# A change to a kernel

A Trainium2 kernel in raw Bass. Each change is traced through the code before it is run; then its result is given, and at the end why.

## The inputs

From the reference program:

~~~python
D_MODEL = 1024
BATCH = 1
SEQ = 256
DEPTH = 2
DEC_BATCH = 8
DEC_SEQ = 1
PAST_LEN = 1024
PAGE_SIZE = 128
N_AB = (DEPTH + 1) // 2
N_C = DEPTH // 2
H_A = 8
DH_A = 64
MOBA_BLOCK = 256
MOBA_TOPK = 3
MOBA_Q_BLOCK = 16
H_B = 8
DK_B = 64
DV_B = 64
RET_CHUNK = 128
H_C = 8
DH_C = D_MODEL // H_C
MLSTM_CHUNK = 128
D_FF = 11 * D_MODEL // 4
CONV_W = 3
ROPE_THETA = 10000.0
EPS = 1e-6
W_A = H_A * DH_A
W_B = H_B * DV_B
W_C = H_C * DH_C
IN_AB = 3 * W_A + 2 * H_B * DK_B + 2 * W_B
IN_C = 4 * W_C + 2 * H_C
AB_SPLITS = (W_A, 2 * W_A, 3 * W_A, 3 * W_A + H_B * DK_B, 3 * W_A + 2 * H_B * DK_B, 3 * W_A + 2 * H_B * DK_B + W_B)
C_SPLITS = (W_C, 2 * W_C, 3 * W_C, 4 * W_C, 4 * W_C + H_C)
F32 = jnp.float32
kernel_name = "moba_retnet_mlstm_convffn_step"
~~~

The reference program's inputs, by name, type and shape:

~~~text
x_prompt: float32 [1, 256, 1024]
x_sample: float32 [8, 1, 1024]
cache_k: float32 [1, 80, 128, 8, 64]
cache_v: float32 [1, 80, 128, 8, 64]
page_table: int32 [8, 8]
state_ret: float32 [1, 8, 8, 64, 64]
state_mlstm_C: float32 [1, 8, 8, 128, 128]
state_mlstm_n: float32 [1, 8, 8, 128]
state_mlstm_m: float32 [1, 8, 8]
state_ffn_conv: float32 [2, 8, 2, 2816]
ab_norm_g: float32 [1, 1024]
ab_w_in: float32 [1, 1024, 3584]
ab_ret_norm_g: float32 [1, 512]
ab_w_out: float32 [1, 1024, 1024]
c_norm_g: float32 [1, 1024]
c_w_in: float32 [1, 1024, 4112]
c_gate_bias: float32 [1, 2, 8]
c_out_norm_g: float32 [1, 1024]
c_w_out: float32 [1, 1024, 1024]
ffn_norm_g: float32 [2, 1024]
ffn_w1: float32 [2, 1024, 2816]
ffn_w3: float32 [2, 1024, 2816]
ffn_conv_w: float32 [2, 3, 2816]
ffn_conv_b: float32 [2, 2816]
ffn_w2: float32 [2, 2816, 1024]
final_norm_g: float32 [1024]
~~~

## The kernel

This version passes the check below. Parts that the changes do not touch are left out, as marked.

~~~python
from contextlib import ExitStack
import concourse.bass as bass
import numpy as np
from concourse import mybir
F32 = mybir.dt.float32
F32R = mybir.dt.float32r
I32 = mybir.dt.int32
ALU = mybir.AluOpType
ACT = mybir.ActivationFunctionType
AX = mybir.AxisListType.X
P = 128
D = 1024
KT = D // P
TP = 256
NB = 8
T = TP + NB
# ... lines 17 to 19 left out
H = 8
DA = 64
# ... lines 22 to 26 left out
EPS = 1e-6
# ... lines 28 to 31 left out
RING = 4
# ... lines 33 to 35 left out
C_ID, C_PERM, C_BONES = 0, 128, 256
C_COS, C_SIN = 384, 384 + T
C_AMASK = C_SIN + T
C_RDIFF = C_AMASK + 384
C_MMASK = C_RDIFF + 384
C_RDEC = C_MMASK + 384
C_GAM = C_RDEC + 16
C_QSEL = C_GAM + 4
# ... lines 44 to 59 stand in the diff
ROPED = list(range(0, 8)) + list(range(12, 20))
JOBS1 = [(n, t, half) for n, t in (("q", 2), ("k", 2), ("v", 2), ("k", 0), ("k", 1), ("v", 0), ("v", 1)) for half in (0, 1)]
CRING = 3
EXP_MAX = 41.0
def jobs_until(u):
    return sum(len(v) for k, v in JOBS_AFTER.items() if k <= u)
# ... lines 66 to 92 left out
def build(nc, consts, x_prompt, x_sample, cache_k, cache_v, page_table, state_ret, state_mlstm_C, state_mlstm_n,
# ... lines 94 to 97 left out
    with ExitStack() as ctx:
        sems = {}
        def sem(name):
            if name not in sems:
                sems[name] = ctx.enter_context(nc.semaphore(name))
            return sems[name]
# ... lines 104 to 111 left out
        raw = [sbuf(ctx, f"w_raw{i}", [P, 8, 256]) for i in range(RING)]
        with ExitStack() as st:
            w_pairs = [sbuf(st, f"v_far{i}", [P, 2, 512]) for i in range(2 * RING)]
        whi = [sbuf(ctx, f"w_hi{i}", [P, 8, P], F32R) for i in range(RING)]
        wlo = [sbuf(ctx, f"w_lo{i}", [P, 8, P], F32R) for i in range(RING)]
# ... lines 117 to 123 left out
        actA = [sbuf(ctx, "actA_hi", [P, KT, T], F32R), sbuf(ctx, "actA_lo", [P, KT, T], F32R)]
        cst = sbuf(ctx, "cst", [P, NCONST])
# ... lines 126 to 131 left out
        rstd = sbuf(ctx, "rstd", [P, T])
        var = sbuf(ctx, "var", [P, T])
        nwt = sbuf(ctx, "nwt", [P, T])
        bank = [ctx.enter_context(nc.psum_tensor(f"bank{i}", [P, 512], F32)) for i in range(8)]
        with ExitStack() as st:
            z0 = sbuf(st, "z0", [P, 28, T])
            tok = {n: sbuf(st, f"tok_{n}", [P, 2, 512]) for n in ("ka", "va", "kb", "vb")}
            tks = {n: sbuf(st, f"tks_{n}", [NB, 512]) for n in ("qa", "ka", "va", "kb", "vb")}
            kv = [sbuf(st, f"kv{i}", [P, 2, 512]) for i in range(4)]
            with ExitStack() as su:
                head_pairs = [sbuf(su, f"v_head{i}", [P, 2, 512]) for i in range(2)]
            smx = [sbuf(st, f"smx{i}", [P, 384]) for i in range(2)]
# ... lines 144 to 148 left out
            s0 = sbuf(st, "s0", [P, 4, NB, DA])
            sm = sbuf(st, "sm", [P, 80])
            pts = sbuf(st, "pts", [P, NPAGE, 64])
            rst = sbuf(st, "rst", [64, 512])
            dgs = sbuf(st, "dgs", [NB, NB, H])
# ... lines 154 to 160 stand in the diff
        prow = [zf[0:32, 8 * T:8 * T + PAST], sqf[0:32, 0:PAST]]
        vdg = [sqf[0:NB, 1024 + 512 * i:1536 + 512 * i].rearrange("p (b e) -> p b e", b=NB) for i in range(2)]
# ... lines 163 to 189 left out
        def as_pair(two_pages):
            return two_pages.rearrange("p (t n) -> p t n", t=2)
# ... lines 192 to 199 stand in the diff
            return 4 + (4 * b + n) % 3
        y_rows = [raw[i][:, 0:4, :].rearrange("p a b -> p (a b)") for i in range(3)]
        x_tok = zf[:, 0:2048].rearrange("p (t n) -> p t n", t=2)
# ... lines 203 to 207 left out
        perm = cst[:, C_PERM:C_PERM + P]
        bones = cst[:, C_BONES:C_BONES + P]
        cos = cst[:, C_COS:C_COS + T]
        sin = cst[:, C_SIN:C_SIN + T]
        eye8 = cst[0:NB, C_ID:C_ID + NB]
        def zt(n, c, a=0, b=T):
            return z0[:, TILE0[n] + c, a:b]
        U_IN0, U_OUT0, U_UP0, U_DN0, U_IN1, U_OUT1, U_UP1, U_DN1, U_END = np.cumsum(
            [0, 28, 8, 44, 32, 34, 8, 44, 32]).tolist()
        E_IN0, E_OUT0, E_UP0, E_DN0, E_IN1, E_OUT1, E_UP1, E_DN1, E_END = np.cumsum(
# ... lines 218 to 224 stand in the diff
            if U_OUT1 <= u < U_OUT1 + 8:
                return u // 2 + (2 if u < U_OUT1 + 4 else -2)
# ... lines 227 to 235 left out
        w_out0 = ab_w_out[0].rearrange("(k p) n -> p k n", p=P)
# ... lines 237 to 243 left out
        def _(sp):
            def load_raw(r, src, i8=0):
                if r >= RING:
                    sp.wait_ge(sem("lo_ready"), 2 * (r - RING) + 2 + i8)
                sp.dma_start(raw[r % RING][:, 0:src.shape[1], :], src).then_inc(sem(f"w_landed{r % RING}"), 16)
            pages = [None]
            def k_pages(j):
                if j % 4 == 0:
                    i = 8 * (j // 4)
                    pages[0] = nc.values_load_multi_w_load_instructions(
                        pg[0:1, i:i + 8], engines=[mybir.EngineType.SP], min_val=0, max_val=NPOOL - 1)[1]
                if j >= KRING:
                    sp.wait_ge(sem("k_reduced"), j - KRING + 1)
                for t in range(2):
                    row = pages[0][2 * (j % 4) + t]
                    sp.dma_start(kv[j % KRING][:, t, :], cache_k[0, bass.ds(row, 1)].rearrange("o p h d -> p (o h d)")
                                 ).then_inc(sem(f"kv_landed{j % KRING}"), 16)
            picked = [None]
            def v_pair(n, s, *freed):
# ... lines 263 to 277 left out
            loaded = 0
# ... lines 279 to 281 left out
            sp.dma_start(cst[:, C_PERM:NCONST], consts[:, C_PERM:NCONST]).then_inc(sem("const_landed"), 16)
            for n in range(1, 14):
                load_raw(n, w_in0[:, :, 256 * n:256 * n + 256])
                if n == 4:
                    sp.wait_ge(sem("pages_landed"), 16)
# ... lines 287 to 325 stand in the diff
            for b in range(NB):
                sp.dma_start(ret_sample[0, b].rearrange("(c q) d e -> (q d) c e", q=2), s0[:, :, b, :]).then_inc(sem("s0_landed"), 16)
# ... lines 328 to 342 left out
            sp.wait_ge(sem("lo_ready"), U_IN1 - 2 * RING + 2)
# ... lines 344 to 369 left out
            sp.wait_ge(sem("lo_ready"), U_OUT1 + 8)
# ... lines 371 to 383 left out
        def _(pool):
# ... lines 385 to 406 left out
            def split_lo(u):
                pool.wait_ge(sem("hi_ready"), u + 1)
                if u == LOOK:
                    pool.wait_ge(sem("lo_ready"), LOOK)
                G.tensor_tensor(wlo[u % RING][:], raw[u // 2 % RING][:, :, first_col(u):first_col(u) + P],
                                whi[u % RING][:].bitcast(F32), ALU.subtract).then_inc(sem("lo_ready"), 1)
            def rope_cos(u):
                r = ROPED.index(u)
                pool.wait_ge(sem("evac"), u + 1)
# ... lines 416 to 422 left out
                pool.wait_ge(sem("sin_prod"), r + 1)
                pool.wait_ge(sem("cos_prod"), r + 1)
                G.tensor_tensor(z0[:, u, :], smx[r % 2][:, 0:T], rmk[r % 2][:, 0:T], ALU.add).then_inc(sem("roped"), 1)
            for u in range(28):
                if u + LOOK < 28:
                    split_lo(u + LOOK)
                if u == 2:
                    pool.wait_ge(sem("ss_done"), 1)
                    G.memset(q2[:].bitcast(F32), 0.0).then_inc(sem("pool_set"), 1)
                if u - 1 in ROPED:
# ... lines 433 to 444 stand in the diff
                                tks["vb"][:, DA * h:DA * h + DA].unsqueeze(1).to_broadcast([NB, NB, DA]),
                                ALU.mult).then_inc(sem("v_diag"), 1)
            pool.wait_ge(sem("gate_act"), 1)
# ... lines 448 to 453 stand in the diff
                for s in range(4):
                    G.memset(ffa[s][:, 0:2], 0.0).then_inc(sem("pool_set"), 1)
# ... lines 456 to 475 left out
            pool.wait_ge(sem("lo_ready"), U_IN1 + 30)
# ... lines 477 to 479 left out
            pool.wait_ge(sem("jobs_out"), len(JOBS) + 6)
# ... lines 481 to 501 left out
            pool.wait_ge(sem("gate_act"), 2)
# ... lines 503 to 506 left out
                    pool.wait_ge(sem("gate_act"), a - 27)
                G.tensor_tensor(z1[:, a:b, :], z1[:, a:b, :], z1[:, a - 8:b - 8, :], ALU.mult).then_inc(sem("mix_gated"), 1)
            for h in range(1, H, 2):
                pool.wait_ge(sem("mix_hi"), H // 2 + h + 2)
                pool.wait_ge(sem("mix_lo"), 5 + h)
                G.tensor_tensor(actA[1][:, h, :], z1[:, 8 + h, :], actA[0][:, h, :].bitcast(F32), ALU.subtract).then_inc(sem("mix_lo"), 1)
            ffn_pool(1, 3)
        @block.scalar
        def _(act):
# ... lines 516 to 531 left out
                    act.wait_ge(sem("mm_done"), u - RING + 1 + i8)
                nk = row_tiles(u)[1]
                A(whi[u % RING][:, 0:nk, :], raw[pair_of(u) % RING][:, 0:nk, first_col(u):first_col(u) + P], ACT.Copy
                  ).then_inc(sem("hi_ready"), 1)
# ... lines 536 to 541 left out
            def rsqrt_seed(name, n, src, tmp, dst):
                act.preload_act_table_set("natural_log_exp_and_others")
                act.wait_ge(sem(f"{name}_var"), n)
                A(tmp, src, ACT.Ln).then_inc(sem("ln_done"), 1)
                lns[0] += 1
                act.wait_ge(sem("ln_done"), lns[0])
                A(dst, tmp, ACT.Exp, scale=-0.5).then_inc(sem(f"{name}_seed"), 1)
# ... lines 549 to 580 left out
                    A(dst, bank[5 + n % 2][0:dst.shape[0], :], ACT.Copy, scale=scale).then_inc(sem("jobs_out"), 1)
            def samp_rows(g, t):
                act.wait_ge(sem("samp_st"), 2 * g + t + 1)
                A(prow[g][:, 512 * t:512 * t + 512], bank[4][0:32, :], ACT.Copy).then_inc(sem("samp_rows"), 1)
            def samp_exp(g):
                act.wait_ge(sem("samp_bias"), g + 1)
                for n in range(NBLK):
                    blk = prow[g][:, MOBA_BLOCK * n:MOBA_BLOCK * n + MOBA_BLOCK]
                    A(blk, blk, ACT.Exp, bias=sm[0:32, 24 + n:25 + n],
                      accum_out=sm[0:32, 32 + n:33 + n]).then_inc(sem("samp_exp"), 1)
                A(sm[0:32, 36:37], sm[0:32, 68:69], ACT.Exp, bias=sm[0:32, 28:29]).then_inc(sem("samp_exp"), 1)
            def samp_pt_out(g):
                act.wait_ge(sem("samp_pt"), g + 1)
                A(pts[:, :, 32 * g:32 * g + 32], bank[4][:, 256:512].rearrange("p (a b) -> p a b", a=NPAGE), ACT.Copy
                  ).then_inc(sem("samp_pt_out"), 1)
            def evac(u):
                act.wait_ge(sem("mm_done"), u + 1)
                A(z0[:, u, :], bank[in0_bank(u)][:, 0:T], ACT.Copy, scale=DA ** -0.5 if u < 4 or 16 <= u < 20 else 1.0
                  ).then_inc(sem("evac"), 1)
            for u in range(U_LATE):
# ... lines 601 to 604 left out
                if u == 0:
# ... lines 606 to 611 left out
                    for l in range(2):
                        act.wait_ge(sem("param_t"), 4 + l)
                        A(convb[l][:].rearrange("p b j f -> p (b j f)"), bank[5 + l][:, 0:352], ACT.Copy).then_inc(sem("param_out"), 1)
                    A(pick3[:], cst[0:64, C_HMASK:C_HMASK + 8], ACT.Copy).then_inc(sem("param_out"), 1)
# ... lines 616 to 623 stand in the diff
                act.dma_start(os_[0].rearrange("b o h d -> (b o) (h d)"), tks[n][:]).then_inc(sem("stored"), 16)
            n_stored += 4
# ... lines 626 to 639 left out
                    act.wait_ge(sem("attn_pv"), h - 1)
                A(ptt[h % 2][:], bank[6][:, 0:384], ACT.Copy).then_inc(sem("attn_pt_out"), 1)
            def attn_out(c):
                act.wait_ge(sem("attn_pv"), 2 * c + 2)
                A(actA[0][:, c, 0:TP], bank[0][:, 0:TP], ACT.Copy).then_inc(sem("attn_hi"), 1)
            def ret_mask(h):
                if h >= 2:
                    act.wait_ge(sem("ret_pv"), h - 1)
                A(rmk[h % 2][:], cst[:, C_RDIFF:C_RDIFF + 384], ACT.Exp, scale=LOG_G[h]).then_inc(sem("ret_mask"), 1)
# ... lines 649 to 716 stand in the diff
                    if n < 7:
                        split_hi(u0 + n + LOOK + 1)
# ... lines 719 to 759 left out
                        act.dma_start(o.rearrange("t (f p) -> t f p", p=P), rows).then_inc(sem("stored"), 16)
# ... lines 761 to 779 left out
            act.wait_ge(sem("stored"), 16 * n_stored)
            act.wait_ge(sem("s0_landed"), 32 * NB)
# ... lines 782 to 807 left out
            act.dma_start(m_prompt[0, 0].rearrange("(h o) -> h o", o=1), g8[:, 2:3]).then_inc(sem("stored"), 16)
# ... lines 809 to 814 left out
                A(dst, bank[4 + n % 4][0:dst.shape[0], :], ACT.Copy).then_inc(sem("jobs_out"), 1)
# ... lines 816 to 823 left out
                    act.wait_ge(sem("jobs_out"), len(JOBS) + 2)
                    A(q3[0:NB, :], ts1["q"][:], ACT.Copy).then_inc(sem("rows_hi"), 1)
                if j == 4:
                    act.wait_ge(sem("jobs_out"), len(JOBS) + 4)
# ... lines 828 to 837 left out
            act.dma_start(m_sample[0], s8[:, 11, :]).then_inc(sem("stored"), 16)
# ... lines 839 to 842 left out
                    act.wait_ge(sem("rows_lo"), 4)
# ... lines 844 to 850 left out
                A(z1[:, h, 0:TP], b[:, 0:TP], ACT.Square).then_inc(sem("head_sq"), 1)
# ... lines 852 to 866 left out
                        A(z1[:, 24:30, :], z1[:, 24:30, :], ACT.Sigmoid).then_inc(sem("gate_act"), 1)
# ... lines 868 to 874 left out
            A(z1[:, 0:8, TP:T], z1[:, 16:24, TP:T], ACT.Square).then_inc(sem("head_sq"), 1)
# ... lines 876 to 878 left out
                A(z1[:, c, :], z1[:, c, :], ACT.Sigmoid).then_inc(sem("gate_act"), 1)
            act.wait_ge(sem("head_out"), 3 * H)
            act.wait_ge(sem("mm_done"), U_OUT1)
            for h in range(H):
                act.wait_ge(sem("ret_mix"), H // 2 + h + 1)
                A(actA[0][:, h, :], z1[:, 8 + h, :], ACT.Copy).then_inc(sem("mix_hi"), 1)
                if h == 2:
                    act.dma_start(C_prompt[0, 0].rearrange("h e d -> e h d"), tk1["k"][:, 0, :].rearrange("p (h d) -> p h d", h=H)
                                  ).then_inc(sem("stored"), 16)
# ... lines 888 to 895 left out
                    act.dma_start(n_prompt[0, 0], R_A[:, 0:DC]).then_inc(sem("stored"), 16)
# ... lines 897 to 899 left out
            act.wait_ge(sem("stored"), 16 * n_stored)
# ... lines 901 to 911 left out
            act.wait_ge(sem("stored"), 16 * n_stored)
            act.wait_ge(sem("row_stored"), 32)
        @block.vector
        def _(dve):
# ... lines 916 to 921 left out
            def split_lo(u, i8=0):
                if u >= U_END:
                    return
                dve.wait_ge(sem("hi_ready"), u + 1 + i8)
                nk = row_tiles(u)[1]
                V.tensor_tensor(wlo[u % RING][:, 0:nk, :], raw[pair_of(u) % RING][:, 0:nk, first_col(u):first_col(u) + P],
                                whi[u % RING][:, 0:nk, :].bitcast(F32), ALU.subtract).then_inc(sem("lo_ready"), 1)
# ... lines 929 to 955 left out
            for rot in (cos, sin):
                step(V.tensor_tensor(rot, rot, rstd[:], ALU.mult))
            def rope_sin(u):
                r = ROPED.index(u)
# ... lines 960 to 966 stand in the diff
                    dve.wait_ge(sem("q_b"), b + 1)
                    dve.wait_ge(sem(f"kv_landed{j % KRING}"), 32 * (j // KRING + 1))
                    V.tensor_tensor(kv[j % KRING][:], kv[j % KRING][:], bank[QUERY_BANK[b]][:, :].unsqueeze(1).to_broadcast([P, 2, 512]),
# ... lines 970 to 973 left out
                                    kv[(j - 1) % KRING][:].rearrange("p t (h d) -> p t h d", h=H), AX, ALU.add).then_inc(sem("k_reduced"), 1)
            def own_scores():
                dve.wait_ge(sem("jobs_out"), JOBS.index(("t", "ka", 2)) + 1)
                step(V.tensor_tensor(prd, tks["qa"][:], tks["ka"][:], ALU.mult))
# ... lines 978 to 980 left out
            def samp_choose(g):
                dve.wait_ge(sem("samp_rows"), 2 * g + 2)
# ... lines 983 to 1002 left out
            def samp_norm(g):
                dve.wait_ge(sem("samp_exp"), 5 * g + 5)
                step(V.tensor_reduce(sm[0:32, 37:38], sm[0:32, 32:37], AX, ALU.add))
                step(V.reciprocal(sm[0:32, 38:39], sm[0:32, 37:38]))
                V.tensor_scalar(sm[0:32, 39:40], sm[0:32, 36:37], sm[0:32, 38:39], None, ALU.mult).then_inc(sem("samp_p"), 1)
                V.tensor_scalar(prow[g], prow[g], sm[0:32, 38:39], None, ALU.mult).then_inc(sem("samp_p"), 1)
            def own_weights(g):
                dve.wait_ge(sem("own_s"), g + 2)
                V.tensor_tensor(dgp[:, 4 * g:4 * g + 4, :], bank[4][0:NB, 0:32].rearrange("p (b h) -> p b h", b=4),
                                eye8[:, 4 * g:4 * g + 4].unsqueeze(2).to_broadcast([NB, 4, H]), ALU.mult).then_inc(sem("own_diag"), 1)
            for u in range(U_LATE):
                if u - 1 in ROPED:
                    rope_sin(u - 1)
# ... lines 1016 to 1033 stand in the diff
                V.tensor_reduce(sm[:, 5 + 2 * s:6 + 2 * s], smx[s][:, 128:384], AX, ALU.max, negate=True).then_inc(sem("attn_nmax"), 1)
            def attn_norm(h):
# ... lines 1036 to 1040 left out
            def attn_lo(c):
                dve.wait_ge(sem("attn_hi"), c + 1)
                V.tensor_tensor(actA[1][:, c, 0:TP], bank[0][:, 0:TP], actA[0][:, c, 0:TP].bitcast(F32),
                                ALU.subtract).then_inc(sem("attn_lo"), 1)
            def ret_weights(h):
# ... lines 1046 to 1093 stand in the diff
            for c in range(4):
                V.scalar_tensor_tensor(z0[:, c, :], z0[:, 24 + c, :], gains[:, G_RET + c:G_RET + c + 1], z0[:, 20 + c, :],
                                       ALU.mult, ALU.mult).then_inc(sem("ret_mix"), 1)
            for c in range(4):
# ... lines 1098 to 1113 stand in the diff
                                ALU.add).then_inc(sem("x_ready"), 1)
            def out_proj(stage, u0, e0, g, dst):
                for n in range(8):
                    split_lo(u0 + n + LOOK)
                    dve.wait_ge(sem("mm_done"), u0 + n + 1)
# ... lines 1119 to 1132 left out
                    dve.wait_ge(sem("mm_done"), u + 1 + i8)
# ... lines 1134 to 1177 left out
                            dve.wait_ge(sem("mm_done"), u_dn + 8 * c + j + 1)
# ... lines 1179 to 1190 left out
                dve.wait_ge(sem("mm_done"), U_IN1 + t + 1)
# ... lines 1192 to 1199 left out
                V.tensor_tensor(dst, ts1[name][:], src.bitcast(F32), ALU.subtract).then_inc(sem("rows_lo"), 1)
            def in1(e, c, scale, i8=0):
                dve.wait_ge(sem("mm_done"), U_IN1 + e + 1 + i8)
# ... lines 1203 to 1311 left out
                dve.wait_ge(sem("mix_hi"), H // 2 + h + 2)
                if h:
                    dve.wait_ge(sem("mix_lo"), 5 + h)
                V.tensor_tensor(actA[1][:, h, :], z1[:, 8 + h, :], actA[0][:, h, :].bitcast(F32), ALU.subtract).then_inc(sem("mix_lo"), 1)
# ... lines 1316 to 1345 left out
        def _(pe):
# ... lines 1347 to 1349 left out
            def claim(b, name, value):
                if b in last_reader:
                    pe.wait_ge(*last_reader[b])
                last_reader[b] = (sem(name), value)
# ... lines 1354 to 1396 left out
            def query(b):
                claim(QUERY_BANK[b], "k_mult", 4 * b + 4)
                if b == 0:
                    pe.wait_ge(sem("rows_lo"), 1)
                    pe.wait_ge(sem("param_out"), 7)
                M(bank[QUERY_BANK[b]][:, :], pick3[:, b:b + 1].to_broadcast([64, P]), q2[:], start=True, stop=True).then_inc(sem("q_b"), 1)
            def samp_st(g, t):
                pe.wait_ge(sem("k_reduced"), 16 * g + 16)
                claim(4, "samp_rows", 2 * g + t + 1)
                for q in range(4):
                    ins = TR(bank[4][0:32, P * q:P * q + P],
                             sc_all[:, 4 * t + q, 4 * g:4 * g + 4, :].rearrange("p b h -> p (b h)"), ident)
                ins.then_inc(sem("samp_st"), 1)
            def own_column():
                claim(4, "own_diag", 2)
                pe.wait_ge(sem("own_diag"), 1)
                for g in range(2):
# ... lines 1414 to 1433 stand in the diff
            def v_round(n):
                g, i = n // 4, n % 4
                pe.wait_ge(sem("samp_pt_out"), g + 1)
                pe.wait_ge(sem(f"v_landed{n}"), 128)
                for t in range(2):
                    for s in range(4):
                        b, page = 4 * g + s, 2 * i + t
                        ins = M(v_out(g, s), pts[:, page, 8 * b:8 * b + 8], v_home[n][s][:, t, :], start=False, stop=page == NPAGE - 1)
                        if t:
                            ins.then_inc(sem("v_used"), 1)
            def in0_unit(u):
                claim(in0_bank(u), "evac", u + 1)
                unit(u, in0_bank(u), actA, ready=("norm_lo", 0) if u == 0 else None)
            for u in range(U_LATE):
                in0_unit(u)
                if u == 0:
# ... lines 1450 to 1458 left out
                    for l in range(2):
                        claim(5 + l, "param_out", 5 + l)
                        for q in range(4):
                            ins = TR(bank[5 + l][:, 88 * q:88 * q + 88], cb_rows[l][:, q, :], ident[0:88, 0:88])
# ... lines 1463 to 1471 stand in the diff
                    for t in range(2):
                        M(bank[6][:, t:t + 1], rstd[0:1, P * t:P * t + P], ones[0:1, 0:1], start=True, stop=True)
                    M(bank[6][0:NB, 2:3], rstd[0:1, TP:T], ones[0:1, 0:1], start=True, stop=True).then_inc(sem("param_t"), 1)
                for n in range(jobs_until(u - 1), jobs_until(u)):
# ... lines 1476 to 1489 stand in the diff
                for t in range(3):
                    ins = TR(bank[6][:, P * t:P * t + P], smx[h % 2][:, P * t:P * t + P], ident)
# ... lines 1492 to 1496 left out
            def attn_pv(h):
                c, r = h // 2, 64 * (h % 2)
                if h % 2 == 0:
                    claim(0, "attn_lo", c + 1)
                pe.wait_ge(sem("attn_pt_out"), h + 1)
                v = tok["va"]
                causal_pv(bank[0][r:r + 64, :], v[:, 0, DA * h:DA * h + DA], v[:, 1, DA * h:DA * h + DA], ptt[h % 2]
                          ).then_inc(sem("attn_pv"), 1)
# ... lines 1505 to 1510 left out
            def ret_pv(h):
# ... lines 1512 to 1514 left out
                pe.wait_ge(sem("ret_masked"), h + 1)
                v = tok["vb"]
# ... lines 1517 to 1608 stand in the diff
                for n in range(8):
                    b = (e0 + n) % RING
# ... lines 1611 to 1839 left out
~~~

## The check

Each version is built for the chip and then run in the instruction-level simulator with its race detector on. The run must end, and the outputs must be finite and agree with the reference within bounds. A version can fail by a data race, a semaphore race, a deadlock, NaN or inf, wrong values, a read of memory that it has not written, or a refusal by the build. The simulator fills memory that was never written with NaN and refuses most reads of bytes that still belong to an earlier tile.

## Change 1, to the kernel above

~~~diff
--- before.py
+++ after.py
@@ -44,16 +44,18 @@
 C_HMASK = C_QSEL + 4
 NCONST = C_HMASK + 8
 G_AB, G_RET, G_C, G_OUT, G_FFN, G_FIN = 0, 8, 12, 20, 28, 44
-JOBS_AFTER = {5: [("t", "qa", 2)], 10: [("t", "ka", 0), ("t", "ka", 1), ("t", "ka", 2)],
-              13: [("t", "va", 0), ("t", "va", 1), ("t", "va", 2)], 21: [("t", "kb", 0), ("t", "kb", 1), ("t", "kb", 2)],
-              24: [("t", "vb", 0), ("t", "vb", 1), ("t", "vb", 2)]}
+JOBS_AFTER = {5: [("t", "qa", 2)], 10: [("t", "ka", 0), ("t", "ka", 1)], 11: [("t", "ka", 2)],
+              13: [("t", "va", 0), ("t", "va", 1)], 14: [("t", "va", 2)], 21: [("t", "kb", 0), ("t", "kb", 1)],
+              22: [("t", "kb", 2)], 24: [("t", "vb", 0), ("t", "vb", 1)], 25: [("t", "vb", 2)]}
 JOBS = [j for u in sorted(JOBS_AFTER) for j in JOBS_AFTER[u]]
-QUERY_AFTER = {6: 0, 9: 1, 12: 2, 16: 3, 20: 4, 21: 5}
-QUERY_BANK = (3, 7, 3, 7, 3, 7, 4, 7)
+QUERY_AFTER = {6 + 2 * b: b for b in range(8)}
+QUERY_BANK = (3, 7) * 4
+ROPE_BANK = (4, 2)
+SQ_BANK = (2, 5, 1, 6)
 KRING = 6
 KPAIRS = 32
-K_FROM = [0] * 8 + [1, 2, 3, 5, 6, 7, 9, 10, 11, 12, 13, 14, 15, 16, 19, 21, 22]
-K_LOADED = {4: 6, 10: 7, 11: 9, 12: 12, 13: 15}
+K_FROM = [0] * 8 + [2, 4, 6, 8, 10, 12, 14, 15, 17, 19, 20, 22, 24, 26, 28, 30, 33]
+K_LOADED = {6: 6, 9: 8, 10: 12, 11: 16, 12: 19, 13: 23}
 U_LATE = 24
 MIX_BANK = (4, 6, 7, 0, 1, 5, 4, 6)
 TILE0 = {"qa": 0, "ka": 4, "va": 8, "qb": 12, "kb": 16, "vb": 20, "gb": 24}
@@ -154,7 +156,7 @@
             dgp = sbuf(st, "dgp", [NB, NB, H])
             pg = sbuf(st, "pg", [1, NB * NPAGE], I32)
         zf = z0[:, :, :].rearrange("p a b -> p (a b)")
-        kdec = zf[:, 4 * T:4 * T + 1024].rearrange("p (t n) -> p t n", t=2)
+        kdec = tok["kb"]
         ovv = tok["kb"]
         prd = rst[0:NB, :]
         sqf = sq[:, :, :].rearrange("p a b -> p (a b)")
@@ -192,8 +194,8 @@
         raw_pairs = [as_pair(raw[r][:, 4 * i:4 * i + 4, :].rearrange("p a b -> p (a b)")) for r in (2, 3, 0, 1) for i in range(2)]
         act_pairs = [as_pair(a[:, 4 * T:4 * T + 1024]) for a in far]
         misc_pairs = act_pairs + [tok["ka"], as_pair(zf[:, 20 * T:20 * T + 1024])]
-        v_home = [raw_pairs[0:4], raw_pairs[4:8], w_pairs[0:4], w_pairs[4:8], kv[0:4], misc_pairs,
-                  head_pairs + [tok["va"], as_pair(zf[:, 16 * T:16 * T + 1024])], kv[0:4]]
+        v_home = [raw_pairs[0:4], raw_pairs[4:8], kv[0:4], w_pairs[0:4], w_pairs[4:8], misc_pairs, kv[0:4],
+                  head_pairs + [tok["va"], as_pair(zf[:, 16 * T:16 * T + 1024])]]
         ww = [cst[:, C_AMASK:C_AMASK + 384], cst[:, C_RDIFF:C_RDIFF + 384]]
         R_I, R_F, R_D, R_T, R_B, R_A, R_M, R_E = (sq[0:H, n, :] for n in range(8))
         def seq_bank(b, n):
@@ -218,7 +220,7 @@
             [0, 28, 8, 44, 8, 34, 8, 44, 8]).tolist()
         y_bank = {(0, 0): 4, (0, 1): (E_DN1 + 4) % RING, (1, 0): 5, (1, 1): 6, (2, 0): (E_DN1 + 5) % RING, (2, 1): (E_DN1 + 6) % RING}
         def in0_bank(u):
-            return u % 3 if u < U_LATE else (u - U_LATE) % 2
+            return u % 2
         def first_col(u):
             return H if u == U_IN1 + 1 else P * (u % 2)
         def pair_of(u):
@@ -287,39 +289,37 @@
                 for j in range(loaded, K_LOADED.get(n, loaded)):
                     k_pages(j)
                 loaded = K_LOADED.get(n, loaded)
-            for r, upto in enumerate((20, 23, 26, 29)):
+            for r, upto in enumerate((27, 30, 32, 32)):
                 for j in range(loaded, upto):
                     k_pages(j)
                 loaded = upto
                 for s in range(2 * (r % 2), 2 * (r % 2) + 2):
                     v_pair(r // 2, s, ("lo_ready", 22 + 2 * r))
-            for j in range(loaded, KPAIRS):
-                k_pages(j)
-            for s in range(4):
-                v_pair(2, s, ("mm_done", 25 + s))
-            for s in range(4):
-                v_pair(3, s)
-            for s in range(4):
-                v_pair(4, s, ("k_reduced", 31 + s if s < 2 else 25 + s))
-            v_pair(5, 0)
-            v_pair(5, 1)
-            v_pair(5, 2, ("stored", 64))
-            v_pair(5, 3)
-            def out0_raw(n, used):
-                sp.wait_ge(sem("v_used"), used)
-                load_raw(U_OUT0 // 2 + n, w_out0[:, :, 256 * n:256 * n + 256])
             sp.wait_ge(sem("k_reduced"), KPAIRS)
             for b in range(NB):
                 sp.dma_start(s0[:, :, b, :], state_ret[0, b].rearrange("(c q) d e -> (q d) c e", q=2)
                              ).then_inc(sem("s0_landed"), 16)
+            for s in range(4):
+                v_pair(2, s)
+            for s in range(4):
+                v_pair(3, s, ("mm_done", 25 + s))
+            for s in range(4):
+                v_pair(4, s)
+            v_pair(5, 0)
+            v_pair(5, 1)
+            v_pair(5, 2, ("stored", 64))
+            v_pair(5, 3, ("jobs_out", len(JOBS)))
+            def out0_raw(n, used):
+                sp.wait_ge(sem("v_used"), used)
+                load_raw(U_OUT0 // 2 + n, w_out0[:, :, 256 * n:256 * n + 256])
             out0_raw(0, 2)
-            v_pair(6, 0, ("attn_pv", H), ("ret_pv", H))
-            v_pair(6, 1)
-            v_pair(6, 2)
-            v_pair(6, 3)
             for s in range(4):
-                v_pair(7, s, ("v_used", 17 + s))
+                v_pair(6, s, ("v_used", 9 + s))
             out0_raw(1, 4)
+            v_pair(7, 0, ("attn_pv", H), ("ret_pv", H))
+            v_pair(7, 1)
+            v_pair(7, 2)
+            v_pair(7, 3)
             out0_raw(2, 6)
             out0_raw(3, 8)
             sp.wait_ge(sem("s_new"), 4)
@@ -433,12 +433,13 @@
                     rope_add(u - 1)
                 if u in ROPED:
                     rope_cos(u)
-            pool.wait_ge(sem("evac"), 28)
-            G.tensor_tensor(z0[:, 24:28, :], z0[:, 24:28, :], rstd[:].unsqueeze(1).to_broadcast([P, 4, T]), ALU.mult
-                            ).then_inc(sem("mix_gated"), 1)
             pool.wait_ge(sem("jobs_out"), len(JOBS))
             pool.wait_ge(sem("q_b"), NB)
             for h in range(H):
+                if h == 2:
+                    pool.wait_ge(sem("evac"), 28)
+                    G.tensor_tensor(z0[:, 24:28, :], z0[:, 24:28, :], rstd[:].unsqueeze(1).to_broadcast([P, 4, T]), ALU.mult
+                                    ).then_inc(sem("mix_gated"), 1)
                 if h >= 2:
                     pool.wait_ge(sem("kv_outer"), h - 1)
                 G.tensor_tensor(vdg[h % 2], eye8.unsqueeze(2).to_broadcast([NB, NB, DA]),
@@ -448,6 +449,11 @@
             pool.wait_ge(sem("ob_prompt"), 4)
             pool.wait_ge(sem("ob_sample"), 2)
             G.tensor_tensor(z0[:, 24:28, :], z0[:, 24:28, :], z0[:, 8:12, :], ALU.mult).then_inc(sem("mix_gated"), 1)
+            pool.wait_ge(sem("v_used"), 20)
+            for n in range(2):
+                pool.wait_ge(sem("hi_ready"), U_OUT0 + n + 1)
+                G.tensor_tensor(wlo[(U_OUT0 + n) % RING][:], raw[(U_OUT0 + n) // 2 % RING][:, :, P * n:P * n + P],
+                                whi[(U_OUT0 + n) % RING][:].bitcast(F32), ALU.subtract).then_inc(sem("lo_ready"), 1)
             def ffn_pool(l, stage):
                 add_squares(stage)
                 pool.wait_ge(sem("x_ready"), 8 * (stage + 1))
@@ -616,8 +622,8 @@
                 if u == 4:
                     act.wait_ge(sem("param_t"), 6)
                     A(rcol[:, 0:3], bank[6][:, 0:3], ACT.Copy).then_inc(sem("param_out"), 1)
-                if u == 23:
-                    samp_rows(0, 0)
+                if u in (20, 21):
+                    samp_rows(0, u - 20)
             act.wait_ge(sem("jobs_out"), len(JOBS) - 3)
             for n, op, os_ in (("ka", k_prompt, k_sample), ("va", v_prompt, v_sample)):
                 act.dma_start(op[0, 0].rearrange("(t p) h d -> p t (h d)", p=P), tok[n][:]).then_inc(sem("stored"), 16)
@@ -649,68 +655,68 @@
             def ob_out(c):
                 act.wait_ge(sem("ret_pv"), 2 * c + 2)
                 A(z0[:, 8 + c, 0:TP], bank[1][:, 0:TP], ACT.Copy).then_inc(sem("ob_prompt"), 1)
-            samp_rows(0, 1)
+            samp_exp(0)
             act.wait_ge(sem("roped"), 16)
             for h in range(H):
                 attn_exp(h)
                 if h == 0:
                     evac(24)
                     evict_jobs(jobs_until(23), jobs_until(24))
+                    samp_rows(1, 0)
                 if h >= 1:
                     attn_scale(h - 1)
                 if h >= 2:
                     attn_pt(h - 2)
                 if h == 1:
-                    samp_exp(0)
                     evac(25)
+                    evict_jobs(jobs_until(24), jobs_until(25))
+                    samp_pt_out(0)
                 if h == 2:
+                    samp_rows(1, 1)
                     evac(26)
                 if h >= 1:
                     ret_mask(h - 1)
                 if h == 2:
                     evac(27)
-                if h == 4:
-                    samp_pt_out(0)
+                if h == 3:
+                    samp_exp(1)
                 if h >= 3 and h % 2:
                     attn_out((h - 3) // 2)
                 if h >= 4 and h % 2 == 0:
                     ob_out((h - 4) // 2)
                 if h == 6:
-                    samp_rows(1, 0)
-                if h == 7:
-                    samp_rows(1, 1)
+                    samp_pt_out(1)
             attn_scale(H - 1)
             attn_pt(H - 2)
             ret_mask(H - 1)
+            act.wait_ge(sem("mix_gated"), 1)
+            A(z0[:, 24:28, :], z0[:, 24:28, :], ACT.Silu).then_inc(sem("gate_act"), 1)
             ob_out(2)
             attn_pt(H - 1)
-            samp_exp(1)
+            ob_out(3)
+            act.wait_ge(sem("ob_sample"), 2)
+            act.wait_ge(sem("ob_prompt"), 4)
+            A(z0[:, 0:4, :], z0[:, 8:12, :], ACT.Square).then_inc(sem("head_sq"), 1)
             attn_out(3)
-            ob_out(3)
-            act.wait_ge(sem("ret_state"), 1)
-            A(rst[:], bank[3][0:64, :], ACT.Copy).then_inc(sem("ob_prompt"), 1)
-            samp_pt_out(1)
-            act.wait_ge(sem("ob_prompt"), 5)
-            act.wait_ge(sem("stored"), 16 * n_stored)
-            act.dma_start(ret_prompt[0, 0].rearrange("h d e -> d h e"), rst[:].rearrange("p (h e) -> p h e", h=H)
-                          ).then_inc(sem("stored"), 16)
-            n_stored += 1
-            act.wait_ge(sem("mix_gated"), 1)
-            A(z0[:, 24:28, :], z0[:, 24:28, :], ACT.Silu).then_inc(sem("gate_act"), 1)
-            act.wait_ge(sem("ob_sample"), 2)
-            A(z0[:, 0:4, :], z0[:, 8:12, :], ACT.Square).then_inc(sem("head_sq"), 1)
-            rsqrt_seed("ret", 4, z0[:, 4:8, :], z0[:, 12:16, :], z0[:, 20:24, :])
             act.wait_ge(sem("v_used"), 16)
             for n in range(2):
+                split_hi(U_OUT0 + n)
+            rsqrt_seed("ret", 4, z0[:, 4:8, :], z0[:, 12:16, :], z0[:, 20:24, :])
+            for n in (2, 3):
                 split_hi(U_OUT0 + n)
             act.wait_ge(sem("v_used"), 24)
             for c in range(4):
                 act.wait_ge(sem("ret_mix"), c + 1)
                 A(actA[0][:, 4 + c, :], z0[:, c, :], ACT.Copy).then_inc(sem("mix_hi"), 1)
             act.wait_ge(sem("samp_o"), 1)
-            A(actA[0][:, 0:4, TP:T], bank[5][:, 0:32].rearrange("p (c b) -> p c b", c=4), ACT.Copy).then_inc(sem("mix_hi"), 1)
-            for n in (2, 3):
-                split_hi(U_OUT0 + n)
+            A(actA[0][:, 0:4, TP:T], bank[4][:, 0:32].rearrange("p (c b) -> p c b", c=4), ACT.Copy).then_inc(sem("mix_hi"), 1)
+            act.wait_ge(sem("ret_state"), 1)
+            A(rst[:], bank[0][0:64, :], ACT.Copy).then_inc(sem("ob_prompt"), 1)
+            act.wait_ge(sem("ob_prompt"), 5)
+            act.wait_ge(sem("stored"), 16 * n_stored)
+            act.dma_start(ret_prompt[0, 0].rearrange("h d e -> d h e"), rst[:].rearrange("p (h e) -> p h e", h=H)
+                          ).then_inc(sem("stored"), 16)
+            n_stored += 1
             act.wait_ge(sem("stored"), 16 * n_stored)
             def out_inputs(stage, u0, g):
                 for n in range(8):
@@ -960,7 +966,7 @@
                 dve.wait_ge(sem("swapped"), r + 1)
                 if r >= 2:
                     dve.wait_ge(sem("roped"), r - 1)
-                V.tensor_tensor(smx[r % 2][:, 0:T], bank[4][:, 0:T], sin, ALU.mult).then_inc(sem("sin_prod"), 1)
+                V.tensor_tensor(smx[r % 2][:, 0:T], bank[ROPE_BANK[r % 2]][:, 0:T], sin, ALU.mult).then_inc(sem("sin_prod"), 1)
             def k_step(j):
                 if j < KPAIRS:
                     b = j // 4
@@ -1016,18 +1022,21 @@
                 if u == 6:
                     dve.wait_ge(sem("rows_hi"), 1)
                     dve.wait_ge(sem("jobs_out"), 1)
-                    V.tensor_tensor(q2[32:32 + NB, :], tks["qa"][:], q2[0:NB, :].bitcast(F32), ALU.subtract).then_inc(sem("rows_lo"), 1)
+                    V.tensor_tensor(q2[32:32 + NB, :], bank[5][0:NB, :], q2[0:NB, :].bitcast(F32), ALU.subtract).then_inc(sem("rows_lo"), 1)
                 if u == 12:
                     own_scores()
+                if u == 22:
+                    samp_choose(0)
                 for j in range(K_FROM[u], K_FROM[u + 1]):
                     k_step(j)
+            samp_norm(0)
             dve.wait_ge(sem("roped"), 16)
             def attn_max(h):
                 s = h % 2
                 dve.wait_ge(sem("attn_s"), h + 1)
                 if h >= 2:
                     dve.wait_ge(sem("attn_pt"), h - 1)
-                V.tensor_tensor(smx[s][:], bank[2 + h % 2][:, 0:384], cst[:, C_AMASK:C_AMASK + 384], ALU.add
+                V.tensor_tensor(smx[s][:], bank[2][:, 0:384], cst[:, C_AMASK:C_AMASK + 384], ALU.add
                                 ).then_inc(sem("attn_masked"), 1)
                 dve.wait_ge(sem("attn_masked"), h + 1)
                 V.tensor_reduce(sm[:, 4 + 2 * s:5 + 2 * s], smx[s][:, 0:128], AX, ALU.max, negate=True)
@@ -1046,48 +1055,47 @@
                 dve.wait_ge(sem("ret_s"), h + 1)
                 dve.wait_ge(sem("ret_mask"), h + 1)
                 V.tensor_tensor(rmk[h % 2][:], bank[5][:, 0:384], rmk[h % 2][:], ALU.mult).then_inc(sem("ret_masked"), 1)
+            def state_new(c):
+                dve.wait_ge(sem("kv_outer"), 2 * c + 2)
+                if c == 0:
+                    dve.wait_ge(sem("s0_landed"), 16 * NB)
+                s0c = s0[:, c, :, :].rearrange("p b e -> p (b e)")
+                V.scalar_tensor_tensor(s0c, s0c, cst[:, C_GAM + c:C_GAM + c + 1], bank[3][:, :], ALU.mult, ALU.add
+                                       ).then_inc(sem("s_new"), 1)
             for h in range(H):
                 attn_max(h)
-                if h == 0:
-                    samp_choose(0)
                 if h >= 1:
                     attn_norm(h - 1)
-                if h == 2:
-                    samp_norm(0)
-                for j in range(22 + 2 * h, min(24 + 2 * h, KPAIRS + 1)):
-                    k_step(j)
+                if h == 1:
+                    own_weights(0)
                 if h >= 2:
                     ret_weights(h - 2)
+                if h == 2:
+                    samp_choose(1)
+                if 3 <= h < 7:
+                    state_new(h - 3)
                 if h == 4:
-                    own_weights(0)
+                    samp_norm(1)
+                if h == 5:
+                    for t in range(2):
+                        V.tensor_tensor(kdec[:, t, :].rearrange("p (h d) -> p h d", h=H), tok["kb"][:, t, :].rearrange("p (h d) -> p h d", h=H),
+                                        cst[:, C_RDEC + 8 * t:C_RDEC + 8 * t + 8].unsqueeze(2).to_broadcast([P, H, DA]),
+                                        ALU.mult).then_inc(sem("ret_masked"), 1)
+                if h == 6:
+                    own_weights(1)
                 if h >= 3 and h % 2:
                     attn_lo((h - 3) // 2)
             attn_norm(H - 1)
-            samp_choose(1)
             ret_weights(H - 2)
             ret_weights(H - 1)
-            attn_lo(3)
-            for t in range(2):
-                V.tensor_tensor(kdec[:, t, :].rearrange("p (h d) -> p h d", h=H), tok["kb"][:, t, :].rearrange("p (h d) -> p h d", h=H),
-                                cst[:, C_RDEC + 8 * t:C_RDEC + 8 * t + 8].unsqueeze(2).to_broadcast([P, H, DA]),
-                                ALU.mult).then_inc(sem("ret_masked"), 1)
-            samp_norm(1)
-            def state_new(c):
-                dve.wait_ge(sem("kv_outer"), 2 * c + 2)
-                s0c = s0[:, c, :, :].rearrange("p b e -> p (b e)")
-                V.scalar_tensor_tensor(s0c, s0c, cst[:, C_GAM + c:C_GAM + c + 1], bank[c][:, :], ALU.mult, ALU.add
-                                       ).then_inc(sem("s_new"), 1)
-            own_weights(1)
-            dve.wait_ge(sem("s0_landed"), 16 * NB)
-            for c in range(4):
-                state_new(c)
             dve.wait_ge(sem("ret_o"), 2)
             for q in range(2):
                 V.tensor_copy(z0[64 * q:64 * q + 64, 8:12, TP:T],
-                              bank[q][64 * q:64 * q + 64, 0:32].rearrange("p (c b) -> p c b", c=4)).then_inc(sem("ob_sample"), 1)
+                              bank[4][64 * q:64 * q + 64, 0:32].rearrange("p (c b) -> p c b", c=4)).then_inc(sem("ob_sample"), 1)
+            attn_lo(3)
             for c in range(4):
                 dve.wait_ge(sem("ret_ss"), c + 1)
-                V.tensor_scalar(z0[:, 4 + c, :], bank[c][:, 0:T], 1.0 / DA, EPS, ALU.mult, ALU.add).then_inc(sem("ret_var"), 1)
+                V.tensor_scalar(z0[:, 4 + c, :], bank[SQ_BANK[c]][:, 0:T], 1.0 / DA, EPS, ALU.mult, ALU.add).then_inc(sem("ret_var"), 1)
             dve.wait_ge(sem("ret_var"), 4)
             newton("ret", 1, z0[:, 4:8, :], z0[:, 0:4, :], z0[:, 20:24, :])
             dve.wait_ge(sem("mix_gated"), 2)
@@ -1098,16 +1106,14 @@
                 dve.wait_ge(sem("mix_hi"), c + 1)
                 V.tensor_tensor(actA[1][:, 4 + c, :], z0[:, c, :], actA[0][:, 4 + c, :].bitcast(F32), ALU.subtract
                                 ).then_inc(sem("mix_lo"), 1)
-            dve.wait_ge(sem("lo_ready"), U_OUT0)
-            for n in range(2):
-                split_lo(U_OUT0 + n)
             dve.wait_ge(sem("v_used"), 32)
             for t in range(2):
-                V.tensor_tensor(ovv[:, t, :].rearrange("p (h d) -> p h d", h=H), bank[7 - t][:, :].rearrange("p (h d) -> p h d", h=H),
+                V.tensor_tensor(ovv[:, t, :].rearrange("p (h d) -> p h d", h=H), bank[(7, 3)[t]][:, :].rearrange("p (h d) -> p h d", h=H),
                                 cst[:, C_HMASK:C_HMASK + 8].unsqueeze(2).to_broadcast([P, H, DA]), ALU.mult).then_inc(sem("samp_own"), 1)
             dve.wait_ge(sem("mix_hi"), 5)
-            V.tensor_tensor(actA[1][:, 0:4, TP:T], bank[5][:, 0:32].rearrange("p (c b) -> p c b", c=4),
+            V.tensor_tensor(actA[1][:, 0:4, TP:T], bank[4][:, 0:32].rearrange("p (c b) -> p c b", c=4),
                             actA[0][:, 0:4, TP:T].bitcast(F32), ALU.subtract).then_inc(sem("mix_lo"), 1)
+            dve.wait_ge(sem("lo_ready"), U_OUT0 + 2)
             split_lo(U_OUT0 + 2)
             def residual(stage, e, d, g, dst, i=0):
                 V.tensor_tensor(x[:, bass.ds(d + i, 1), :], x[:, bass.ds(d + i, 1), :], bank[e % RING][:, 0:T].unsqueeze(1),
@@ -1414,20 +1420,21 @@
                     ins = M(bank[4][0:32, g:g + 1], dgs[:, 4 * g:4 * g + 4, :].rearrange("p b h -> p (b h)"), ones[0:NB, 0:1],
                             start=True, stop=True)
                 ins.then_inc(sem("own_s"), 1)
-            def samp_turn(g):
+            def own_turn(g):
                 claim(4, "own_diag", g + 3)
                 pe.wait_ge(sem("samp_p"), 2 * g + 1)
                 M(bank[4][0:NB, 0:32], sm[0:32, 39:40].to_broadcast([32, NB]), ident[0:32, 0:32], start=True, stop=True
                   ).then_inc(sem("own_s"), 1)
+            def samp_turn(g):
                 claim(4, "samp_pt_out", g + 1)
                 pe.wait_ge(sem("samp_p"), 2 * g + 2)
                 for page in range(NPAGE):
                     ins = TR(bank[4][:, 256 + 32 * page:288 + 32 * page], prow[g][:, P * page:P * page + P], ident[0:32, 0:32])
                 ins.then_inc(sem("samp_pt"), 1)
             def v_out(g, s):
-                return bank[7 - g][32 * s:32 * s + H, :]
+                return bank[(7, 3)[g]][32 * s:32 * s + H, :]
             def v_own(g):
-                claim(7 - g, "samp_own", g + 1)
+                claim((7, 3)[g], "samp_own", g + 1)
                 pe.wait_ge(sem("own_diag"), g + 3)
                 for s in range(4):
                     M(v_out(g, s), dgp[:, 4 * g + s, :], tks["va"][:], start=True, stop=False)
@@ -1463,9 +1470,9 @@
                         ins.then_inc(sem("param_t"), 1)
                 if u - 1 in ROPED:
                     r = ROPED.index(u - 1)
-                    claim(4, "sin_prod", r + 1)
+                    claim(ROPE_BANK[r % 2], "sin_prod", r + 1)
                     pe.wait_ge(sem("evac"), u)
-                    M(bank[4][:, 0:T], perm, z0[:, u - 1, :], start=True, stop=True).then_inc(sem("swapped"), 1)
+                    M(bank[ROPE_BANK[r % 2]][:, 0:T], perm, z0[:, u - 1, :], start=True, stop=True).then_inc(sem("swapped"), 1)
                 if u == 4:
                     claim(6, "param_out", 8)
                     pe.wait_ge(sem("dve_step"), 5)
@@ -1476,14 +1483,16 @@
                     job(n)
                 if u in QUERY_AFTER:
                     query(QUERY_AFTER[u])
-                if u >= 22:
-                    samp_st(0, u - 22)
+                if u in (20, 21):
+                    samp_st(0, u - 20)
+                if u == 22:
+                    own_column()
             def attn_s(h):
                 c, r = h // 2, 64 * (h % 2)
-                claim(2 + h % 2, "attn_masked", h + 1)
+                claim(2, "attn_masked", h + 1)
                 q, k = z0[r:r + 64, c, :], z0[r:r + 64, 4 + c, :]
-                M(bank[2 + h % 2][:, 0:128], q[:, 0:128], k[:, 0:128], start=True, stop=True)
-                M(bank[2 + h % 2][:, 128:384], q[:, 128:256], k[:, 0:256], start=True, stop=True).then_inc(sem("attn_s"), 1)
+                M(bank[2][:, 0:128], q[:, 0:128], k[:, 0:128], start=True, stop=True)
+                M(bank[2][:, 128:384], q[:, 128:256], k[:, 0:256], start=True, stop=True).then_inc(sem("attn_s"), 1)
             def attn_p(h):
                 claim(6, "attn_pt_out", h + 1)
                 pe.wait_ge(sem("attn_p"), 2 * h + 2)
@@ -1517,92 +1526,93 @@
                 causal_pv(bank[1][r:r + 64, :], v[:, 0, DA * h:DA * h + DA], v[:, 1, DA * h:DA * h + DA], rmk[h % 2]
                           ).then_inc(sem("ret_pv"), 1)
             def ret_state():
-                claim(3, "ob_prompt", 5)
+                claim(0, "ob_prompt", 5)
                 pe.wait_ge(sem("ret_masked"), H + 2)
                 for h in range(H):
                     for t in range(2):
-                        ins = M(bank[3][0:64, DA * h:DA * h + DA], kdec[:, t, DA * h:DA * h + DA],
+                        ins = M(bank[0][0:64, DA * h:DA * h + DA], kdec[:, t, DA * h:DA * h + DA],
                                 tok["vb"][:, t, DA * h:DA * h + DA], start=t == 0, stop=t == 1)
                 ins.then_inc(sem("ret_state"), 1)
             def state_update(h):
                 c, r = h // 2, 64 * (h % 2)
                 if h % 2 == 0:
-                    claim(c, "s_new", c + 1)
+                    claim(3, "s_new", c + 1)
                 pe.wait_ge(sem("v_diag"), h + 1)
-                M(bank[c][r:r + 64, :], tks["kb"][:, DA * h:DA * h + DA], vdg[h % 2].rearrange("p b e -> p (b e)"),
+                M(bank[3][r:r + 64, :], tks["kb"][:, DA * h:DA * h + DA], vdg[h % 2].rearrange("p b e -> p (b e)"),
                   start=True, stop=True).then_inc(sem("kv_outer"), 1)
             def ret_o(q, c):
                 if c == 0:
                     pe.wait_ge(sem("s_new"), 4)
-                    claim(q, "ob_sample", q + 1)
+                    if q == 0:
+                        claim(4, "ob_sample", 2)
                 r = slice(64 * q, 64 * q + 64)
                 for b in range(NB):
-                    ins = M(bank[q][r, 8 * c + b:8 * c + b + 1], s0[r, c, b, :], zt("qb", c)[r, TP + b:TP + b + 1],
+                    ins = M(bank[4][r, 8 * c + b:8 * c + b + 1], s0[r, c, b, :], zt("qb", c)[r, TP + b:TP + b + 1],
                             start=True, stop=True)
                 if c == 3:
                     ins.then_inc(sem("ret_o"), 1)
             def ret_squares(c):
                 pe.wait_ge(sem("head_sq"), 1)
-                claim(c, "ret_var", c + 1)
-                M(bank[c][:, 0:T], bones, z0[:, c, :], start=True, stop=True).then_inc(sem("ret_ss"), 1)
+                claim(SQ_BANK[c], "ret_var", c + 1)
+                M(bank[SQ_BANK[c]][:, 0:T], bones, z0[:, c, :], start=True, stop=True).then_inc(sem("ret_ss"), 1)
             attn_s(0)
-            attn_s(1)
             in0_unit(24)
-            own_column()
             for n in range(jobs_until(23), jobs_until(24)):
                 job(n)
-            query(6)
+            samp_st(1, 0)
+            attn_s(1)
             for h in range(1, H + 1):
+                if h == 1:
+                    own_turn(0)
                 if h >= 3:
                     ret_pv(h - 3)
                 attn_p(h - 1)
                 if h + 1 < H:
                     attn_s(h + 1)
+                if h == 1:
+                    in0_unit(25)
+                    for n in range(jobs_until(24), jobs_until(25)):
+                        job(n)
+                    samp_turn(0)
                 if h == 2:
                     in0_unit(26)
-                    query(7)
                     pe.wait_ge(sem("jobs_out"), len(JOBS))
                 if h >= 2:
                     attn_pv(h - 2)
                 ret_s(h - 1)
                 if h == 1:
-                    in0_unit(25)
+                    samp_st(1, 1)
                 if h == 2:
                     in0_unit(27)
-                if h == 4:
-                    samp_turn(0)
+                if 2 <= h < 6:
+                    state_update(2 * h - 4)
+                    state_update(2 * h - 3)
                 if h == 5:
+                    own_turn(1)
+                if h == 6:
+                    samp_turn(1)
+                if h == 3:
                     v_own(0)
-                if h >= 5:
-                    v_round(h - 5)
-                if h >= 6 and h < 8:
-                    samp_st(1, h - 6)
-            attn_pv(H - 1)
+                if h == 7:
+                    v_own(1)
+                if h >= 3:
+                    v_round(h - 3)
+                if h >= 7:
+                    for c in range(4):
+                        ret_o(h - 7, c)
             ret_pv(H - 2)
             ret_pv(H - 1)
-            ret_state()
-            pe.wait_ge(sem("attn_lo"), 4)
-            pe.wait_ge(sem("ob_prompt"), 4)
-            for h in range(4):
-                state_update(h)
-            samp_turn(1)
-            for h in range(4, 8):
-                state_update(h)
-            v_own(1)
-            v_round(4)
-            for q in range(2):
-                for c in range(4):
-                    ret_o(q, c)
-            v_round(5)
+            attn_pv(H - 1)
             for c in range(4):
                 ret_squares(c)
             v_round(6)
+            ret_state()
             v_round(7)
-            claim(5, "mix_lo", 5)
+            claim(4, "mix_lo", 5)
             pe.wait_ge(sem("samp_own"), 2)
             for t in range(2):
                 for c in range(4):
-                    ins = M(bank[5][:, 8 * c + 4 * t:8 * c + 4 * t + 4], ovv[:, t, P * c:P * c + P],
+                    ins = M(bank[4][:, 8 * c + 4 * t:8 * c + 4 * t + 4], ovv[:, t, P * c:P * c + P],
                             cst[:, C_QSEL:C_QSEL + 4], start=True, stop=True)
             ins.then_inc(sem("samp_o"), 1)
             def out_proj(stage, u0, e0, ready=None):
~~~

### Trace

1. Hunks in order.
- Constants: sample-row jobs move one unit later; eight queries at u = 6, 8, …, 20 on banks 3 and 7; new `ROPE_BANK`, `SQ_BANK`; new K schedule.
- `kdec` becomes `tok["kb"]` itself, no longer `zf` columns.
- `v_home` is permuted; `in0_bank` is `u % 2`.
- SP: K loads, state loads and `v_pair` are reordered.
- Pool: the gate multiply moves to h == 2; Pool takes over low halves of two out-projection units.
- ACT: `samp_rows`, `samp_exp`, `samp_pt_out`, Silu, Square and the `ret_prompt` store move.
- DVE: rope banks, `q2` from bank 5, `samp_choose` earlier, `attn_max` on bank 2 only, `state_new` and the `kdec` multiplies inside the head loop, sample output in bank 4.
- PE: `own_turn` is split from `samp_turn`; `state_update`, `v_round`, `ret_o` move into the head loop; `ret_state` uses bank 0.

2. Queries against K steps. `QUERY_AFTER` gives b at u = 6 + 2b. K_FROM[8..] is 2, 4, 6, 8, …, so j = 0, 1 run at u = 7 (query 0 at u = 6), j = 4 at u = 9 (query 1 at u = 8), and j = 28 at u = 21 (query 7 at u = 20). Each wait for `q_b` b + 1 is on a query that PE issues no later. K_FROM[24] = 33 covers `k_reduced` 32.

3. `q2` low half now reads bank 5, where job 0 left its rows. Can a later job overwrite bank 5 first? The next bank-5 job is n = 2, at u = 10; PE's `query(0)` at u = 6 waits `rows_lo` 1, which the DVE read raises. Ordered.

4. Bank 4 early. Rope r = 14 uses bank 4 at u = 19; `samp_st(0, 0)` at u = 20 goes through `claim`, which waits the last `sin_prod`. Then `samp_st(0, 1)`, `own_column`, `samp_st(1, 0)`, `own_turn(0)`, `samp_turn(0)` and `samp_st(1, 1)` each claim in turn. `samp_rows(1, 0)` sits at ACT h == 0, `own_weights(0)` at DVE h == 1, `samp_pt_out(0)` at ACT h == 1. Each PE claim is served by work those engines reach without needing the later PE step; no cycle shows.

5. `prow[0]` is z0 tiles 8 to 11. `samp_rows(0, ·)` fills it at u = 20, 21, after the `va` jobs of u = 13, 14. `ob_out(0)` overwrites tile 8 at ACT h = 4 after `ret_pv` 2; `samp_turn(0)` reads `prow[0]` at PE h = 1, before `ret_pv(1)`. In-order TensorE completion closes it.

6. V homes. Round 2 and round 6 share `kv[0:4]`; `v_pair(6, s, ("v_used", 9 + s))` waits the round-2 use of slot s. Round 5's last pair lies in z0 20 to 23, which `rsqrt_seed("ret", …)` later writes; the seed waits `ret_var` 4, hence `ret_ss`, issued by `ret_squares` after `v_round(5)` at PE h = 8. Closed.

7. `lo_ready`: Pool raises the two extra counts after `hi_ready`, and DVE waits `U_OUT0 + 2` before its own `split_lo(U_OUT0 + 2)`. Single order.

8. `kdec = tok["kb"]` in place. Does anyone need the undecayed rows? The printed stores take `ka` and `va`; the state product takes `kdec`. `ovv` shares the memory, but DVE writes it after `v_used` 32, raised by `v_round(7)`, which follows `ret_state()` on PE. Data lifetime closes.

9. The count of `ret_masked` is another matter. DVE raises it in `ret_weights(h)` and, twice, in the `kdec` multiplies. Before, all eight `ret_weights` came first, so count h + 1 meant head h. Now by hand:
- DVE h = 2: `ret_weights(0)`, count 1; h = 3: 2; h = 4: 3.
- h = 5: `ret_weights(3)`, count 4; then the `kdec` pair, counts 5 and 6.
- h = 6: `ret_weights(4)`, count 7; h = 7: `ret_weights(5)`, count 8; afterwards 9 and 10.
The reader is outside every hunk: `pe.wait_ge(sem("ret_masked"), h + 1)` in `ret_pv`. `ret_pv(4)` waits 5 and `ret_pv(5)` waits 6, both met by the `kdec` pair. `ret_pv(6)` waits 7, met by `ret_weights(4)`, and `ret_pv(7)` waits 8, met by `ret_weights(5)`. Only `ret_state`'s H + 2 = 10 still means what it says.

10. Does something else order these? For `ret_pv(4)` at PE h = 7: `samp_turn(1)` at PE h = 6 claims bank 4 after `own_turn(1)` and so waits `own_diag` 4, from `own_weights(1)`, which DVE issues after `ret_weights(4)` in h = 6. That one is saved by accident.
For `ret_pv(5)`, first in PE h = 8: `ret_weights(5)` is in DVE h = 7, after `attn_max(7)` and `attn_norm(6)`. Besides `ret_masked` itself, PE h = 7 waits on `ob_prompt` 2, `attn_p` 14 (fed through `attn_norm(6)`, before `ret_weights(5)`), `attn_pt_out`, `own_diag` 4, `s_new` 4 (`state_new(3)`, DVE h = 6), `samp_pt_out` 2 and `v_landed4` 128. None follows `ret_weights(5)`. `attn_lo` 3, which does follow it, is claimed by `attn_pv(6)`, after `ret_pv(5)` in h = 8.

11. So PE may read `rmk[1]` for head 5 while DVE's `V.tensor_tensor(rmk[h % 2][:], bank[5][:, 0:384], rmk[h % 2][:], ALU.mult)` writes it, or before. The left-out lines of `ret_pv` come before its wait; the printed accumulator bank there is 1, drained by ACT's `ob_out`, which does not wait for DVE. `ret_s`'s claim of bank 5 is left out, so whether it is weakened too stays undecided. For the tail: `ret_pv(6)` and `ret_pv(7)` follow `attn_pv(6)`, whose `attn_lo` 3 does not cover `ret_weights(6)` or `ret_weights(7)`, both after DVE h = 7. Those pairs are bare as well.

12. Is it a semaphore race? All `ret_masked` increments come from DVE in its own queue order, so the counter's history is fixed; the wait is simply too low. The Trainium skill's overview says engines run in parallel and synchronize only through semaphores, and that unsynced access to the same memory is a hazard.

13. Weighing: no earlier certain deadlock or build refusal appears; shapes and banks stay legal. The missing order exists on every schedule, which a race detector reports whatever the timing. Wrong retention output for heads 5 to 7 could follow, but behind the race. The forecast is a data race on `rmk` between `ret_weights` and `ret_pv`, caused by the moved `kdec` increments.

Verdict before the run: it fails with a data race (chance of passing: 4 in 100).

### Result

The version failed with a data race.

~~~text
PsumBankConflict: PSUM bank conflict (core 0): PE WRITE(bank5) and the earlier DVE READ(bank5) both use PSUM bank 5, partitions 0-31, and nothing orders them: the earlier instruction is DVE instruction #190 and engine PE is only synchronized with DVE instructions through #189.
Prior Instruction I-4603 : DVE TensorTensor wait:S[ret_mask]>=5 out=[dt.float32@rmk0_set:[[384, 128], [1, 384]]] in=[dt.float32@bank5_set:[[512, 128], [1, 384]], dt.float32@rmk0_set:[[384, 128], [1, 384]]] op=AluOpType.mult  update:S[ret_masked]++1
Current Instruction I-7112 :  PE Matmult wait:S[ret_masked]>=5 out=[dt.float32@bank5_set:[[512, 128], [1, 256]]] in=[dt.float32@z0_set+476784:[[7392, 64], [1, 256]], dt.float32@z0_set+477840:[[7392, 64], [1, 128]]] start_tensor_calc=True stop_tensor_calc=True tile_size=(64, 128) tile_position=(64, 0) 
~~~

## Trying a fix

Steps 9 and 11 found it: the `kdec` pair lifts `ret_masked` to 5 and 6 early. The message's `ret_masked` >= 5 is likely `ret_s(5)` claiming bank 5; the unordered reader, waiting `ret_mask` >= 5, is `ret_weights(4)`. A separate `kdec_ready` restores both waits and keeps the early multiplies.

~~~diff
--- before.py
+++ after.py
@@ -1081,5 +1081,5 @@
                         V.tensor_tensor(kdec[:, t, :].rearrange("p (h d) -> p h d", h=H), tok["kb"][:, t, :].rearrange("p (h d) -> p h d", h=H),
                                         cst[:, C_RDEC + 8 * t:C_RDEC + 8 * t + 8].unsqueeze(2).to_broadcast([P, H, DA]),
-                                        ALU.mult).then_inc(sem("ret_masked"), 1)
+                                        ALU.mult).then_inc(sem("kdec_ready"), 1)
                 if h == 6:
                     own_weights(1)
@@ -1528,5 +1528,5 @@
             def ret_state():
                 claim(0, "ob_prompt", 5)
-                pe.wait_ge(sem("ret_masked"), H + 2)
+                pe.wait_ge(sem("kdec_ready"), 2)
                 for h in range(H):
                     for t in range(2):
~~~

`ret_masked` again counts one per head, so every wait for h + 1 covers `ret_weights(h)`, and `ret_state` waits for both multiplies. The stricter waits close no cycle: `ret_weights(4)` needs only PE h = 5 and ACT h = 5, and the later heads follow likewise. One more semaphore is needed, which should fit. The main risk is a second fault in this wide reordering, hidden so far by the stop at bank 5. Chance of passing: 82 in 100.

The patched version passed the check.

The run confirms the patch as a whole; neither hunk was tested alone, and the patched version was not run on a chip. It cures the fault and keeps the early multiplies; the cost is one semaphore. Moving the `kdec` pair after `ret_weights(H - 1)` would also do, at the price of that part of the change. That the matmul is in `ret_s(5)` follows from the message: its `z0` offset 476784 is partition 64, tile 14, the query of head 5. That its wait comes from the claim of bank 5 is inferred, since those lines are left out. The forecast's "needs only PE h = 5 and ACT h = 5" is too narrow: DVE first passes `state_new(0)`, which also waits `s0_landed` from SP.

## Why change 1 failed

The rule is that a wait for a count on a shared counter covers an instruction that raises it only if the count cannot be reached without that instruction's increment. Here the heads and the `kdec` pair share `ret_masked`, and `ret_pv` and the bank 5 claim of `ret_s` take h + 1 as a head number. In the earlier kernel the multiplies stood after `ret_weights(H - 1)`, which made the shared counter sound.

A run on a chip could go wrong: the PSUM page of the Trainium skill says such a bank collision is not arbitrated, raises `PSUM_COLLISION` and corrupts reads, and an early matmul replaces the scores. Not run.

The trace in hindsight. Step 9 decided it. Its "The reader" is one too few, since the message shows a score matmul waiting on the same counter, and its "Only" passes over counts 1 to 4, which still mean heads 0 to 3. The cause is right, but step 13's "data race on `rmk` between `ret_weights` and `ret_pv`" is not the pair reported: that one is on bank 5, met in PE h = 6, before `ret_pv(5)` in h = 8.

Step 1 is too wide in "sample-row jobs move one unit later": the `qa` job stays at u = 5. Step 2 is false in "j = 28 at u = 21": `K_FROM[22]` is 28, so j = 28 runs at u = 22. Query 7 at u = 20 still precedes it.

Step 11 left open whether `ret_s`'s claim of bank 5, whose lines are left out, is weakened too; the message shows that it is. No run reported the `rmk` race for heads 5 to 7; the patched version removes it by the same change.

To carry over. When a producer that shares a counter moves among the counter's other increments, recount every wait on that counter, bank claims included, and check that each value still stands for the instruction meant.
